# A change to a kernel

A Trainium2 kernel in Tile. Each change is traced through the code before it is run; then its result is given, and at the end why.

## The inputs

From the reference program:

~~~python
D_MODEL = 1024
BATCH = 1
SEQ = 512
DEPTH = 1
HG_HEADS = 8
HG_DK = 128
HG_DV = D_MODEL // HG_HEADS
HG_CHUNK = 32
NSA_HEADS = 8
NSA_GROUPS = 2
NSA_REP = NSA_HEADS // NSA_GROUPS
NSA_DK = 128
NSA_DV = 128
CMP_BLOCK = 32
CMP_STRIDE = 16
CMP_HIDDEN = 128
SLC_BLOCK = 64
SLC_TOPK = 16
WINDOW = 512
Q_BLOCK = 64
FORCE_SCORE = 1e4
REL_BUCKETS = 32
REL_MAX_DIST = 128
N_GROUPS = 4
EXP_PER_GROUP = 8
N_EXPERTS = N_GROUPS * EXP_PER_GROUP
TOPK_IN_GROUP = 2
D_EXPERT = D_MODEL // 2
MOE_BLOCK = 128
ALPHA = (2 * DEPTH) ** 0.25
BETA = (8 * DEPTH) ** -0.25
SPLITS = (HG_HEADS * HG_DK, HG_HEADS * HG_DK, HG_HEADS * HG_DV, HG_HEADS * HG_DV,
          NSA_HEADS * NSA_DK,
          NSA_GROUPS * NSA_DK, NSA_GROUPS * NSA_DV,
          NSA_GROUPS * NSA_DK, NSA_GROUPS * NSA_DV,
          NSA_GROUPS * NSA_DK, NSA_GROUPS * NSA_DV,
          3 * NSA_HEADS, D_MODEL, D_MODEL)
D_IN = sum(SPLITS)
ATTN_HEADS = 8
HEAD_DIM = 64
ATTN_WIDTH = ATTN_HEADS * HEAD_DIM
def setup_inputs(seed=0):
    out = dict(first_inputs(seed))
    for name, value in second_inputs(seed + 1).items():
        if name != "x":
            out[name + "_2"] = value
    return out
def setup_inputs(seed=0):
    import zlib
    import numpy as np
    out = dict(_drawn_inputs(seed))
    spreads = {}
    factors = {'b_in': 5.132,
     'hg_lb_logits': 3.791,
     'hg_norm_w': 4.41,
     'cmp_pos_k': 8.0,
     'cmp_w1_k': 3.522,
     'cmp_b1_k': 8.0,
     'cmp_w2_k': 3.661,
     'cmp_pos_v': 5.787,
     'cmp_b1_v': 8.0,
     'rel_bias': 2.907,
     'router_grp_b': 8.0,
     'router_exp_b': 5.01,
     'norm_mix_g_2': 8.0,
     'norm_ffn_g_2': 5.503,
     'norm_final_g_2': 2.893,
     'b_fgate_2': 8.0,
     'b_router_group_2': 8.0,
     'b_router_expert_2': 8.0}
    for name, (base, spread) in spreads.items():
        noise = np.random.default_rng([zlib.crc32(name.encode()), seed]).standard_normal(out[name].shape)
        drawn = base * np.exp(spread * noise) if base else spread * noise
        out[name] = __import__('jax').numpy.asarray(drawn.astype(out[name].dtype))
    for name, factor in factors.items():
        out[name] = (out[name] * factor).astype(out[name].dtype)
    return out
~~~

## The kernel

This version passes the check below. Parts that the changes do not touch are left out, as marked.

~~~python
import math
from contextlib import ExitStack
import numpy as np
import concourse.bass as bass
import concourse.tile as tile
from concourse import mybir
F32 = mybir.dt.float32
F32R = mybir.dt.float32r
BF16 = mybir.dt.bfloat16
U8 = mybir.dt.uint8
I32 = mybir.dt.int32
AF = mybir.ActivationFunctionType
ALU = mybir.AluOpType
AX = mybir.AxisListType
PSUM = bass.MemoryType.PSUM
DRAM = bass.MemoryType.DRAM
P = 128
T = 512
TB = 4
D = 1024
KC = 8
NH = 8
NE = 32
# ... lines 24 to 26 left out
NQUAD = 8
# ... lines 28 to 40 left out
CAP = 64
# ... lines 42 to 64 left out
def _constants():
# ... lines 66 to 71 left out
    c[:, C_IO64:C_IO64 + CAP] = np.arange(1, CAP + 1)
# ... lines 73 to 78 left out
    c[:, C_THR:C_THR + 7] = CAP * np.arange(1, 8) + 1
    c[:, C_THR + 7] = 1e9
    e = np.arange(NE)
    c[:, C_KR:C_KR + NE] = np.where(e < NS, 1e6, 0.0) - e
    c[0:NE, C_KC] = np.where(e < NS, 1e6, 0.0) - e
    c[0:NE, C_EC] = e
# ... lines 85 to 93 left out
def _ap(t, off, dims):
    return bass.AP(tensor=t.tensor, offset=t.offset + off, ap=[list(t.ap[0])] + [list(d) for d in dims])
def _groups():
# ... lines 97 to 107 left out
    assert n64 == N64 and n32 == NE
    return units
class _Slots:
    def __init__(self):
        self.s = []
        self.n = 0
    def add(self, pool, stack, n, side="left"):
        self.s += [pool(stack, side=side) for _ in range(n)]
    def tile(self, shape, dt, tag=None, name=None, **kw):
        self.n += 1
        return self.s[(self.n - 1) % len(self.s)].tile(shape, dt, tag=tag, name=name, **kw)
class _Tag:
    def __init__(self, pool, tag, bufs):
        self.pool, self.tag, self.bufs = pool, tag, bufs
    def tile(self, shape, dt, tag=None, name=None, **kw):
        return self.pool.tile(shape, dt, tag=self.tag, name=name, bufs=self.bufs)
class _Parts:
    shape = (P, KC, T)
    def __init__(self, t):
# ... lines 127 to 132 stand in the diff
    def tile(self, shape, dt, tag=None, name=None, **kw):
        return self.pool.tile(shape, dt, tag=tag, name=name, bufs=2)
class _Pools:
    def __init__(self, tc):
        self.tc = tc
        self.n = 0
    def __call__(self, stack, bufs=1, side="left", space=None):
        self.n += 1
        kw = {"space": space} if space is not None else {"side": side}
        if space is not DRAM:
            kw["reuse_waits"] = "tile"
        return stack.enter_context(self.tc.tile_pool(name=f"p{self.n}", bufs=bufs, **kw))
def body(tc, I, out, dbg=None):
    nc = tc.nc
    V, S, G, PE, SY = nc.vector, nc.scalar, nc.gpsimd, nc.tensor, nc.sync
    dbg = dbg or {}
    pool = _Pools(tc)
    uid = [0]
    def tl(pl, shape, dt=F32, tag=None, bufs=None):
        uid[0] += 1
        kw = {} if bufs is None else {"bufs": bufs}
        return pl.tile(list(shape), dt, tag=tag, name=f"{tag}_{uid[0]}", **kw)
    def f(ap):
        return ap.bitcast(F32)
    top = ExitStack()
    with top:
        dr = pool(top, space=DRAM)
        modd = tl(dr, [2, 6144], tag="modd")
        skew = tl(dr, [NH, RL], tag="skew")
        skew2 = tl(dr, [NH, P, RL], tag="skew2")
        fdr = tl(dr, [NH, T], tag="fdr")
# ... lines 164 to 169 stand in the diff
        identr = tl(cp, [P, P], F32R, tag="identr")
        tri = tl(cp, [P, 2 * P], BF16, tag="tri")
        epsc = tl(cp, [P, 4], tag="epsc")
        mhalf = tl(cp, [P, 4], tag="mhalf")
        ones32 = tl(cp, [P, 32], tag="ones32")
        one_c = epsc[:, 1:2]
        zero_c = epsc[:, 2:3]
        cols = tl(cp, [P, 114], tag="cols")
        ln1c = tl(cp, [P, 16], tag="ln1c")
        ncols = tl(cp, [P, 68], tag="ncols")
        cact = tl(cp, [P, 16], tag="cact")
        lbc = tl(cp, [P, 24], tag="lbc")
        mod1c = tl(cp, [P, 16], tag="mod1c")
        sc1p = tl(cp, [P, 8], tag="sc1p")
        modx = tl(cp, [P, 4, 16], tag="modx")
        big = pool(top)
        acc_ = tl(big, [P, TB * D], tag="acc")
# ... lines 187 to 189 left out
        lo_ = tl(big, [P, TB * D], F32R, tag="lo")
        h_hi, h_lo = [t.rearrange("p (k t) -> p k t", k=KC) for t in (hi_, lo_)]
        hh, hl = [t.rearrange("p (t d) -> p t d", t=TB) for t in (hi_, lo_)]
        def act(out_, in_, fn, bias=None, scale=1.0, accum=None):
            kw = {} if accum is None else {"accum_out": accum}
            S.activation(out_, in_, fn, bias=zero_c[:in_.shape[0]] if bias is None else bias, scale=scale, **kw)
        def split(hi, lo, src, he=None, le=None):
# ... lines 197 to 200 left out
            (le or V).tensor_tensor(lo, src, f(hi), op=ALU.subtract)
# ... lines 202 to 204 left out
        def row(pl, src_ap, n, tag, bufs=None):
# ... lines 206 to 208 left out
        def modrow(pl, b, i, tag, bufs=None):
# ... lines 210 to 214 left out
        def mm3(o, ah, al, bh, bl, first, last):
            PE.matmul(o, ah, bh, start=first, stop=False)
            PE.matmul(o, ah, bl, start=False, stop=False)
            PE.matmul(o, al, bh, start=False, stop=last)
        def proj_n(o, w, n0, n1, xh, xl, tb):
            t = slice(tb * P, tb * P + P)
            for k in range(KC):
                ah, al = (xh[:, k, t], xl[:, k, t]) if len(xh.shape) == 3 else (xh[:, k, tb, :], xl[:, k, tb, :])
                mm3(o, ah, al, w[0][:, k, n0:n1], w[1][:, k, n0:n1], k == 0, k == KC - 1)
        def proj_t(o, w, c0, xh, xl, m=P):
            for k in range(KC):
                mm3(o[0:m], w[0][:, k, c0:c0 + m], w[1][:, k, c0:c0 + m], xh[:, k, :], xl[:, k, :], k == 0, k == KC - 1)
            return o
        def load_split(wp, src, le=None, width=256, pieces=1, defer=False):
            n = src.shape[1]
# ... lines 230 to 260 left out
        def dump(name, hi, lo):
            if name in dbg:
                with ExitStack() as es:
                    dp = pool(es)
                    for k in range(KC):
                        t_ = tl(dp, [P, T], tag="dbgt")
                        td = t_ if len(hi.shape) == 3 else t_.rearrange("p (t j) -> p t j", t=TB)
                        V.tensor_add(td, f(hi[:, k]), f(lo[:, k]))
                        SY.dma_start(dbg[name][:, k, :], t_)
        def router_w(pl, ws, bs):
            w = tl(pl, [P, KC, 36], tag="rw", bufs=1)
            b = tl(pl, [P, 36], tag="rb", bufs=1)
            for ap, c0, n in ws:
                SY.dma_start(w[:, :, c0:c0 + n], ap.rearrange("(k p) f -> p k f", p=P))
            for ap, c0, n in bs:
                SY.dma_start(b[:, c0:c0 + n], ap.partition_broadcast(P))
            return w, b
        def fold_router(pl, rw, scol, shcol, bank, ln=None):
# ... lines 279 to 281 left out
            t1 = tl(pl, [P, 36], tag="rw1", bufs=1)
            V.memset(ones, 1.0)
            def wide(c):
                return c.unsqueeze(2).to_broadcast([P, KC, 36])
            def total(x):
                V.tensor_reduce(t1, x.rearrange("p k n -> p n k"), axis=AX.X, op=ALU.add)
                o = bank("tr")
                PE.matmul(o[:, 0:36], ones, t1, start=True, stop=True)
# ... lines 290 to 299 left out
            def centre():
                V.scalar_tensor_tensor(wf, total(wf).unsqueeze(1).to_broadcast([P, KC, 36]), -1.0 / D, wf,
# ... lines 302 to 311 left out
        class Route:
            def __init__(self, lgt, bank):
                def t_(shape, tag, dt=F32):
                    return tl(rp, shape, dt, tag="r_" + tag, bufs=1)
                self.lgt, self.bank = lgt, bank
                self.t = {k: t_([P, TB, n], k) for k, n in (("ge", 4), ("og", 4), ("ex", 4), ("sel", 8), ("ae", 8),
                                                            ("o1", 8), ("o2", 8), ("pick", 8), ("wv", NE))}
                c = t_([P, 9, TB], "c")
                self.c = {k: c[:, i] for i, k in enumerate(("gm", "gi", "m1", "i1", "m2", "i2", "gp", "e2", "w1"))}
                self.t4 = t_([P, TB, 4, 8], "t4")
                self.rb = t_([P, TB, NE], "rb", BF16)
            def first_max(self, l, io, n, a, b, m, e, ix, o):
# ... lines 324 to 332 left out
                yield lambda: V.tensor_tensor(e, l, m.unsqueeze(2).to_broadcast(w), op=ALU.is_equal)
                yield lambda: V.tensor_tensor(e, e, io, op=ALU.mult)
                yield lambda: V.tensor_reduce(ix, e, axis=AX.X, op=ALU.min)
                yield lambda: V.tensor_tensor(o, io, ix.unsqueeze(2).to_broadcast(w), op=ALU.is_equal)
            def step(self, a, b):
                n = b - a
                t = self.t
                ts = slice(a, b)
                lg, le = self.lgt[:, ts, 0:4], self.lgt[:, ts, 4:36].rearrange("p t (g e) -> p t g e", g=4)
                ig = cst[:, C_IG:C_IG + 4].unsqueeze(1).to_broadcast([P, n, 4])
                ie = cst[:, C_IE:C_IE + 8].unsqueeze(1).to_broadcast([P, n, 8])
                yield from self.first_max(lg, ig, 4, a, b, "gm", "ge", "gi", "og")
                t4, sel, pick = self.t4[:, ts], t["sel"][:, ts], t["pick"][:, ts]
                og4 = t["og"][:, ts].unsqueeze(3).to_broadcast([P, n, 4, 8])
                yield lambda: V.tensor_tensor(t4, le, og4, op=ALU.mult)
                yield lambda: V.tensor_reduce(sel, t4.rearrange("p t g e -> p t e g"), axis=AX.X, op=ALU.add)
                yield from self.first_max(sel, ie, 8, a, b, "m1", "ae", "i1", "o1")
                yield lambda: V.scalar_tensor_tensor(sel, t["o1"][:, ts], -3e38, sel, op0=ALU.mult, op1=ALU.add)
                yield from self.first_max(sel, ie, 8, a, b, "m2", "ae", "i2", "o2")
                yield lambda: V.tensor_add(pick, t["o1"][:, ts], t["o2"][:, ts])
                yield lambda: V.tensor_tensor(self.rb[:, ts].rearrange("p t (g e) -> p t g e", g=4), og4,
                                              pick.unsqueeze(2).to_broadcast([P, n, 4, 8]), op=ALU.mult)
            def rank(self, a, b):
# ... lines 356 to 358 left out
                for tb in range(a, b):
                    for t2 in range(tb + 1):
                        PE.matmul(o[:, NE * tb:NE * tb + NE], tri[:, 0:P] if t2 == tb else tri[:, P:2 * P], self.rb[:, t2, :],
                                  start=t2 == 0, stop=t2 == tb)
                V.scalar_tensor_tensor(rt[:, ts], o[:, NE * a:NE * b].rearrange("p (t e) -> p t e", t=n), 1.0, self.rb[:, ts],
                                       op0=ALU.add, op1=ALU.mult)
                if "posm" in dbg and b == TB:
                    SY.dma_start(dbg["posm"], rt)
            def sort(self):
                def t_(shape, tag, dt=F32):
                    return tl(rp, shape, dt, tag="s_" + tag, bufs=1)
                o = self.bank("tr")
                for t2 in range(TB):
                    PE.matmul(o[:, 0:NE], tri[:, P:2 * P], self.rb[:, t2, :], start=t2 == 0, stop=t2 == TB - 1)
                for t2 in range(TB):
                    PE.matmul(o[0:NE, NE:NE + 4], self.rb[:, t2, :], tri[:, P:P + 4], start=t2 == 0, stop=t2 == TB - 1)
                u = tl(rp, [P, P], tag="r_t4", bufs=1)
                kr, capx, dg = u[0:NE, 0:NE], u[:, NE:2 * NE], u[0:NE, 2 * NE:2 * NE + NE // 2].bitcast(BF16)
                self.oh, self.capx, self.eo = kr, capx, u[0:1, 3 * NE:4 * NE].bitcast(I32)
                sm = t_([NE, 12], "sm")
                kc, c32, pm, th = sm[:, 0:1], sm[:, 1:2], sm[0:1, 3:4], sm[0:1, 4:12]
                self.pos = sm[:, 2:3]
                yield lambda: V.scalar_tensor_tensor(kr, o[0:NE, 0:NE], float(CAP), cst[0:NE, C_KR:C_KR + NE], op0=ALU.mult, op1=ALU.add)
                yield lambda: V.scalar_tensor_tensor(kc, o[0:NE, NE:NE + 1], float(CAP), cst[0:NE, C_KC:C_KC + 1],
# ... lines 383 to 386 left out
                yield lambda: V.tensor_scalar(dg, ident[0:NE, 0:NE], c32, None, op0=ALU.mult)
                PE.matmul(o[:, 64:64 + NE], tri[0:NE, P:2 * P], dg, start=True, stop=True)
                yield lambda: V.tensor_scalar(capx, o[:, 64:64 + NE], -32.0, None, op0=ALU.add)
                yield lambda: V.tensor_tensor(kr[0:1], o[0:1, 0:NE], capx[0:1], op=ALU.subtract)
# ... lines 391 to 394 left out
            def permute(self, bk, rT, wT):
                oh, eo = self.oh, self.eo
                V.tensor_scalar(oh, cst[0:NE, C_IO64:C_IO64 + NE], self.pos, None, op0=ALU.is_equal)
                for src, dst in ((rt, rT), (self.t["wv"], wT)):
# ... lines 399 to 409 left out
                wp_ = o[:, P:2 * P].rearrange("p (t e) -> p t e", t=TB)
# ... lines 411 to 439 left out
        def weave(*gens):
            gens = list(gens)
            while gens:
                for g in list(gens):
                    st = next(g, None)
                    if st is None:
                        gens.remove(g)
                    else:
                        st()
# ... lines 449 to 452 left out
        def gather_k(o, d, hs, k, tbs, first=True, last=True):
# ... lines 454 to 470 left out
        def late(n, go):
            for _ in range(n):
                yield lambda: None
            yield go
        def local(pl, w):
            return lambda: tl(pl, [P, TB, w], F32R, tag="D"), lambda: tl(pl, [P, KC, w], tag="xT")
        def kept(pl, q):
            def cut(t):
                return t.rearrange("p a (b w) -> p (a b) w", w=4 * CAP)
            return (lambda: cut(tl(pl, [P, KC // 4, T], F32R, tag=f"chi{q % 4}")),
                    lambda: cut(tl(pl, [P, KC // 2, T], tag=f"clo{q % 2}")))
        mcol = [None]
# ... lines 483 to 494 left out
        class Lead:
            def __init__(self, hs, banks, area):
                self.hs, self.area = hs, area
                self.d = area(0)[0]()
                self.o = [b.rearrange("p (k s) -> p k s", k=2) for b in banks]
            def hot(self, a, b):
                onehot(self.d[:, a:b], rt[:, a:b, 0:4], 4)
# ... lines 502 to 508 left out
            def slots(self, bank):
                return self.d, self.xT, slot_weights(self.d, wl, bank("tr"), [(0, 2, CAP), (2, 2, CAP)], rp)
        class Moe:
            def __init__(self, w1, w3, w2, F, wpool, npre, more=0):
                self.w = [w.rearrange("(q b) d f -> q b d f", b=4) for w in (w1, w3, w2)]
                self.we = [w1, w3, w2]
                self.F, self.FC = F, F // P
                self.wpool, self.more = wpool, more
                self.units = _groups()
                self.groups = [g for u in self.units for g in u]
                js = [self.thunks(self.at(*g), wpool, p_, ne=g[1]) for p_, g in enumerate(self.groups)]
                first = [2 * g[1] for g in self.groups]
                nd = [self.FC // 2 * g[1] for g in self.groups]
                self.upto = []
                self.jobs = []
                for p_, j_ in enumerate(js):
                    self.jobs += j_[0:first[p_]]
                    if p_:
                        self.jobs += js[p_ - 1][-nd[p_ - 1]:]
                    self.jobs += j_[first[p_]:-nd[p_]]
                    self.upto.append(len(self.jobs))
                self.jobs += js[-1][-nd[-1]:]
                self.tiles = {}
                self.done = 0
                self.emit(npre)
            def at(self, e0, ne, cap):
                regs = {}
                def get(i, j):
                    if e0 < NS:
                        return self.we[i][e0 + j]
                    if j not in regs:
                        regs[j] = nc.values_load(self.route.eo[0:1, e0 + j:e0 + j + 1], engines=[SY.engine], min_val=0, max_val=NE - 1,
                                                 skip_runtime_bounds_check_because="places are a permutation of the experts")
                    return self.we[i][bass.ds(regs[j], 1)].rearrange("a d f -> (a d) f")
                return get
            def emit(self, n):
                while self.done < min(n, len(self.jobs)):
                    self.jobs[self.done](self.tiles)
                    self.done += 1
            def thunks(self, get, wpool, key, half=1, ne=2):
                def kview(ap):
                    return ap.rearrange("(k p) f -> p k f", p=P)
                def rows2(ap, k0, n):
                    v = ap.rearrange("(a p r) f -> p a r f", p=P, r=2)
                    if n == 1:
                        return v[:, k0 // 2, k0 % 2, :].unsqueeze(1).unsqueeze(1)
                    return v[:, k0 // 2:(k0 + n) // 2]
                def mk(nm, j, s_, shape, parts):
                    def go(d):
                        t = tl(wpool, shape, tag="w")
                        for dst, src in parts:
# ... lines 560 to 563 left out
                F = self.F
# ... lines 565 to 590 left out
            def run(self, hs, acc, grow, side, lead, keep, area, route):
                F, FC = self.F, self.FC
                big_ = F == 512
                es = ExitStack()
                with es:
                    mps = pool(es, space=PSUM)
                    nb = {"m": 1, "gu": 5, "y": 2} if big_ else {"m": 1, "gu": 3, "y": 2, "c": 2}
                    cb = "y" if big_ else "c"
                    def bk(tag):
                        return tl(mps, [P, 512], tag=tag, bufs=nb[tag])
                    mpx = [None]
                    def gather(pmx, wlx, pl, gs, ar):
                        w = P * len(gs)
                        d = ar[0]()[:, :, 0:w]
                        for pp, (e0, ne, cap) in enumerate(gs):
                            onehot(d[:, :, P * pp:P * pp + P], pmx[:, :, e0:e0 + ne], ne, cap)
                        xT = ar[1]()[:, :, 0:w]
                        kb = 512 // w
                        for k2 in range(KC // kb):
                            o = bk("gu").rearrange("p (k s) -> p k s", k=kb)
                            for kk in range(kb):
                                gather_k(o[:, kk], d, hs, kb * k2 + kk, range(TB))
                            place(xT, kb * k2, kb, o, k2)
                        return d, xT, slot_weights(d, wlx, bk("m"), gs, rp if pl is None else pl)
                    def gateup(ga, pp, ws, key, half=1, last=False, mid=None, ne=2):
                        kg = 4 // half
                        d, xT, wsl = ga
                        mp = mpx[0]
                        def spread(DT=None):
                            o = bk("m")
                            for tb in range(TB):
                                PE.matmul(o[:, tb * P:(tb + 1) * P], d[:, tb, P * pp:P * pp + P], identr, start=True, stop=True)
                            if DT is None:
                                DT = tl(mp, [P, T], F32R, tag="DT", bufs=None if half > 1 else 2 if big_ else ND2)
                            S.copy(DT, o)
                            return DT
                        sg = tl(mp, [P, F], tag="sgm")
                        gu = [bk("gu") for _ in range(F // 256)]
                        for i in range(F // 256):
                            for k in range(KC):
                                for j in range(ne):
                                    cap = P // ne
                                    c0 = P * pp + cap * j
                                    w = ws[key, "gu"[i] if big_ else "gu", j, k // kg][:, k % kg // 2]
                                    w = w[:, k % min(kg, 2)] if big_ else w[:, :, k % min(kg, 2), :]
                                    o = gu[i][cap * j:cap * j + cap]
                                    PE.matmul(o if big_ else o.rearrange("p (i f) -> p i f", i=2), xT[:, k, c0:c0 + cap], w,
# ... lines 638 to 640 left out
                        ga_, up_ = gu if big_ else (gu[0][:, 0:F], gu[0][:, F:2 * F])
                        act(sg, ga_, AF.Silu)
                        V.scalar_tensor_tensor(sg, sg, wsl[:, pp:pp + 1], up_, op0=ALU.mult, op1=ALU.mult)
                        return spread if last else spread(), sg
                    def finish(st, ws, key, half=1, le=G, last=False, ne=2):
                        DT, sg = st
                        mp = mpx[0]
                        if last:
                            if not ends:
                                self.wpool.n += (self.kt - self.wpool.n) % len(self.wpool.s)
                            kt = [tl(self.wpool, [P, 4, 512], tag="w").bitcast(F32R) for _ in range(2)]
                            DT = DT(kt[0][:, 0, :])
# ... lines 653 to 655 left out
                        few = half > 1 or big_
                        oT = o[:, 0:F].rearrange("p (k t) -> p k t", k=FC)
                        os_ = [bk("y"), bk("y")]
                        gT = tl(mp, [P, FC, P], tag="gy" if few else "sgm", bufs=1 if few else 2)
# ... lines 660 to 669 left out
                        def scale(n):
                            sl = slice(512 * n, 512 * n + 512)
                            yh, yl = ys[n] = [kt[n][:, 1 + i, :] if last else
                                              tl(mp, [P, 512], F32R, tag=t, bufs=1 if few else NY2) for i, t in enumerate(("yh", "yl"))]
                            yt = tl(mp, [P, 512], tag="sgm") if few and last and n else \
                                tl(mp, [P, 512], tag="gy" if few else "yt", bufs=1 if few else 2)
                            V.tensor_tensor(yt, os_[n], grow[:, sl], op=ALU.mult)
                            split(yh, yl, yt, le=le)
                        def back(o, tb, n, first=True, fin=True):
                            for i in range(2):
                                PE.matmul(o, DT[:, tb * P:(tb + 1) * P], ys[n][i], start=first and i == 0, stop=fin and i == 1)
                        def comb(tb, n):
                            sl = slice(512 * n, 512 * n + 512)
                            o = bk(cb)
                            back(o, tb, n)
                            V.tensor_add(acc[:, tb, sl], acc[:, tb, sl], o)
                        if few and not last:
                            for n in range(2):
                                scale(n)
                                for tb in range(TB):
                                    comb(tb, n)
                            return None
                        for n in range(2):
                            scale(n)
                        if last:
                            ends.append(back)
                            return None
                        def combine():
                            for i in range(2 * TB):
                                comb(i % TB, i // TB)
# ... lines 700 to 731 stand in the diff
                                            return s_[k] if k in s_ else s_.__missing__(k)
# ... lines 733 to 738 stand in the diff
                        self.wpool.add(pool, keep, 1)
                    self.wpool.add(pool, es, self.more, side)
                    mpx[0] = pool(es, bufs=2, side=side)
                    late = [None]
                    self.route = route
                    ng = len(self.groups)
                    held = ng - (1 if big_ else NE2)
                    def down(st, p_):
                        cm = finish(st, self.tiles, p_, le=G if p_ + 1 < ng else V, last=p_ >= held, ne=self.groups[p_][1])
                        if late[0]:
                            late[0]()
                        late[0] = cm
                    st = None
                    p_ = 0
                    for q, gs in enumerate(self.units):
                        for pp, (e0, ne, cap) in enumerate(gs):
                            if p_ == 1:
# ... lines 756 to 761 stand in the diff
                            p_ += 1
                    self.emit(len(self.jobs))
                    down(st, ng - 1)
                    def comb_ends(tb, n, bk, cb):
                        sl = slice(512 * n, 512 * n + 512)
                        o = bk(cb)
                        for i, back in enumerate(ends):
                            back(o, tb, n, i == 0, i + 1 == len(ends))
                        V.tensor_add(acc[:, tb, sl], acc[:, tb, sl], o)
                    return comb_ends
        SC = P ** -0.5
        pa = ExitStack()
        rx = ExitStack()
        wp = pool(rx, side="right")
        ps = pool(pa, space=PSUM)
        BANKS = {"pj": 3, "tr": 2, "up": 1, "o": 2}
        def bank(tag="pj"):
# ... lines 779 to 800 left out
        def ada(which, sc, colt=None):
# ... lines 802 to 805 left out
            SY.dma_start(bt, bass.AP(tensor=bsrc.tensor, offset=bsrc.offset, ap=[[512, 4], [0, 32], [1, 512]]))
# ... lines 807 to 827 left out
            if gain:
                nt = tl(adp, [P, 512], tag="adan")
                nsrc = I[gain][0]
                SY.dma_start(nt[h_], bass.AP(tensor=nsrc.tensor, offset=nsrc.offset, ap=[[512, 2], [0, 32], [1, 512]]))
# ... lines 832 to 845 left out
        def tick(n=1):
            for _ in range(n):
                next(ticks, None)
        def win(c0, n=256):
            w = load_split(wp, I["w_in"][0, :, c0:c0 + n], le=G)
            tick(TK[min(c0, 6664) // 1024])
            return w
        with ExitStack() as es:
# ... lines 854 to 884 left out
            V.tensor_copy(cwide, e[:, 0:8].unsqueeze(2).to_broadcast([P, 8, 32]))
            xn = tl(s0, [P, TB, D], tag="xn")
            xT = o_f
            first = ada0(s0, cwide, b0c)
            for tb in range(TB):
                next(first)
# ... lines 891 to 902 left out
                V.tensor_scalar(xt, xt, mu, rs, op0=ALU.subtract, op1=ALU.mult)
# ... lines 904 to 913 left out
            for c0, pl in ((1024, s0), (0, wp), (2048, wp)):
                lo, hi = [tl(pl, [P, KC, 256], F32R, tag=t, bufs=1 if pl is s0 else 2) for t in ("wlo", "whi")]
                r = tl(wp, [P, KC, 256], tag="raw", bufs=2) if c0 < 2048 else tl(s0, [P, KC, 256], tag="wr")
                pre.append((hi, lo, r, c0))
            acc0 = [bank(), bank(), bank(), bank("up"), bank("o")]
            wi0 = pre[2]
            def fetch(hf, ws):
                for hi, lo, r, c0 in ws:
                    SY.dma_start(r[:, 4 * hf:4 * hf + 4, :], I["w_in"][0, 512 * hf:512 * hf + 512, c0:c0 + 256].rearrange("(k p) f -> p k f", p=P))
            def shift(hf):
                V.tensor_scalar(sc1p[:, 4 * hf:4 * hf + 4], mod1c[:, 8 + 4 * hf:12 + 4 * hf], 1.0, None, op0=ALU.add)
            def parts(k, ws):
                for hi, lo, r, c0 in ws:
                    split(hi[:, k, :], lo[:, k, :], r[:, k, :], le=G)
            def ready(k):
                act(h_hi[:, k, :], xT[:, k, :], AF.Identity, bias=mod1c[:, k:k + 1], scale=sc1p[:, k:k + 1])
                V.tensor_scalar(xT[:, k, :], xT[:, k, :], sc1p[:, k:k + 1], mod1c[:, k:k + 1], op0=ALU.mult, op1=ALU.add)
                V.tensor_tensor(h_lo[:, k, :], xT[:, k, :], f(h_hi[:, k, :]), op=ALU.subtract)
# ... lines 932 to 940 left out
            for _ in range(4):
                next(first)
            fetch(0, pre[:2])
            next(first)
            shift(0)
            with tc.manual_schedule(engines={PE.engine}):
                for k in range(4):
                    ready(k)
                    parts(k, pre[:2])
                    fq(k)
                    for _ in range(2):
                        next(first)
                fetch(0, pre[2:])
                next(first)
                for k in range(4):
                    parts(k, pre[2:])
                    iv(k)
                    if k == 0:
                        next(first)
                shift(1)
                fetch(1, pre)
                for k in range(4, KC):
                    ready(k)
                    parts(k, pre[:2])
                    fq(k)
                for k in range(4, KC):
                    parts(k, pre[2:])
# ... lines 968 to 993 left out
        with ExitStack() as es:
# ... lines 995 to 1006 left out
            def hg_proj(hp):
                c0 = 256 * hp
# ... lines 1009 to 1050 left out
            def hg_head(h, sg, q, g, ve):
# ... lines 1052 to 1093 left out
                for n in range(4):
                    def block(j, i0, w0, kx, qx):
                        PE.matmul(ap_[32 * j:32 * j + 32, n * P + i0:n * P + i0 + w0], kx, qx, start=True, stop=True)
                    for j in range(4):
                        c0 = n * P + 32 * j
                        block(j, 32 * j, 32, kd[:, c0:c0 + 32], qi[:, c0:c0 + 32])
                    for j in range(3):
                        c0 = n * P + 32 * j
# ... lines 1102 to 1134 left out
                t1 = tl(hg, [P, T], tag="t1", bufs=1)
# ... lines 1136 to 1183 left out
        with ExitStack() as es:
# ... lines 1185 to 1324 left out
            def scores(h, br, qs):
# ... lines 1326 to 1328 left out
                pp = tl(ns, [P, 1280], tag="pp", bufs=3)
                mx = tl(ns, [P, 12], tag="nmx", bufs=3)
                for qb in range(4):
# ... lines 1332 to 1335 left out
                    pr = pp[:, POFF[qb]:POFF[qb] + n]
# ... lines 1337 to 1340 left out
                for qb in range(4):
                    n = P * (qb + 1)
                    G.tensor_scalar(pp[:, POFF[qb]:POFF[qb] + n], pp[:, POFF[qb]:POFF[qb] + n],
                                    mx[:, 8 + qb:9 + qb], gate[:, 3 - qb, 3 * h + 1 + br:3 * h + 2 + br],
                                    op0=ALU.mult, op1=ALU.mult)
                return pp
            def values(h, br, pp, op):
                g = h // 4
                for kb in range(4):
                    n = P * (4 - kb)
                    tp = bank("up")
                    for qb in range(kb, 4):
                        PE.transpose(tp[:, P * (qb - kb):P * (qb - kb) + P],
                                     pp[:, POFF[qb] + P * kb:POFF[qb] + P * kb + P], ident)
                    ph, pl_ = [tl(ns, [P, T], F32R, tag=t) for t in ("pth", "ptl")]
                    split(ph[:, 0:n], pl_[:, 0:n], tp[:, 0:n])
                    mm3(op[:, P * kb:T], *[p_[:, kb, P * g:P * g + P] for p_ in vv[br]], ph[:, 0:n], pl_[:, 0:n],
                        br == 0 and kb == 0, False)
            def cmp_scores(h, qs):
# ... lines 1360 to 1369 left out
                V.tensor_tensor(cs, cs, cx[:, 0:4].unsqueeze(2).to_broadcast([P, 4, 32]), op=ALU.subtract)
# ... lines 1371 to 1375 left out
                V.tensor_tensor(cs, cs, cx[:, 8:12].unsqueeze(2).to_broadcast([P, 4, 32]), op=ALU.mult)
# ... lines 1377 to 1386 left out
            for h in range(NH):
# ... lines 1388 to 1390 left out
                for _ in range(FILL[h]):
# ... lines 1392 to 1401 left out
        gx = ExitStack()
        gp = pool(gx)
        rt = tl(rp, [P, TB, NE], tag="rt")
        wl = tl(rp, [P, TB, NE, 2], F32R, tag="wl")
        nex = tl(rp, [P, 2], I32, tag="nex")
        mg_hi, mg_lo = [t.rearrange("p (t k j) -> p k t j", t=TB, k=KC) for t in (hi_, lo_)]
        tx = ExitStack()
# ... lines 1409 to 1416 left out
        with ExitStack() as es:
# ... lines 1418 to 1427 left out
        slots = _Slots()
        slots.add(pool, rx, NA1, "right")
        wp2 = pool(rx, side="right")
        lt = pool(tx, bufs=2, side="right")
# ... lines 1432 to 1440 left out
        for tb in range(TB):
            SY.dma_start(acc[:, tb, :], I["x"][0, tb * P:(tb + 1) * P, :])
        lgt = tl(rp, [P, TB, 36], tag="lgt")
        r1 = Route(lgt, bank)
# ... lines 1445 to 1449 left out
        def W(tb, c0, n=2, o=None):
            o = bank() if o is None else o
            for c in range(c0, c0 + n):
                proj_n(o[:, 256 * (c % 2):256 * (c % 2) + 256], wo[c], 0, 256, mg_hi, mg_lo, tb)
            return o
        def E(tb, c0, o, n=2):
            cs = slice(256 * c0, 256 * (c0 + n))
            y = acc[:, tb, cs]
            t = tl(lt, [P, 512], tag="yo")[:, 0:256 * n]
            V.tensor_tensor(t, o[:, 256 * (c0 % 2):256 * (c0 % 2 + n)], g1[:, cs], op=ALU.mult)
            V.scalar_tensor_tensor(y, y, ALPHA, t, op0=ALU.mult, op1=ALU.add)
            if n == 1 or tb == TB - 1:
                for c in range(c0, c0 + n):
                    V.bn_stats(st1[:, tb, c, :], acc[:, tb, 256 * c:256 * c + 256])
            else:
                V.bn_stats(st1[:, tb, c0 // 2, :], y)
        def A(tb):
            ml[tb] = finish_stats(lt, st1[:, tb] if tb == TB - 1 else st1[:, tb, 0:2], "l2")
        def turn_(tb, c0, n=2):
            if c0 == 0:
                hT[tb] = tl(rows, [P, KC, P], tag="hTr", bufs=1)
            tp = bank("tr")
            for k in range(2 * n):
                kk = 2 * c0 + k
                PE.transpose(tp[:, k * P:(k + 1) * P], acc[:, tb, kk * P:(kk + 1) * P], ident)
            S.copy(hT[tb][:, 2 * c0:2 * c0 + 2 * n, :], tp[:, 0:2 * n * P].rearrange("p (k t) -> p k t", k=2 * n))
# ... lines 1476 to 1480 left out
        def Y(tb):
            y = acc[:, tb, :]
            mu, rs = ml[tb]
            V.scalar_tensor_tensor(y, y, mu, lg_, op0=ALU.subtract, op1=ALU.mult)
# ... lines 1485 to 1492 left out
        def lo_(tb, i=0):
            sl, h2 = los[tb, i]
            yield lambda: V.tensor_tensor(hl[:, tb, sl], h2, f(hh[:, tb, sl]), op=ALU.subtract)
        def H(tb, parts=1):
# ... lines 1497 to 1500 left out
            n = D // parts
            for i in range(parts):
                sl = slice(n * i, n * i + n)
                act(h2[:, sl], acc[:, tb, sl], AF.Identity, bias=nm, scale=rs)
                S.copy(hh[:, tb, sl], h2[:, sl])
                los[tb, i] = sl, h2[:, sl]
            S.mul(acc[:, tb, :], acc[:, tb, :], ALPHA)
        with tc.manual_schedule(engines={V.engine, G.engine, PE.engine}):
# ... lines 1509 to 1511 left out
            E(0, 0, o00)
            E(1, 0, o10)
# ... lines 1514 to 1517 left out
            E(0, 2, o01)
            A(0)
# ... lines 1520 to 1526 left out
            E(1, 2, o11)
            A(1)
# ... lines 1529 to 1533 left out
            weave(lo_(0))
            W(2, 1, 1, o20)
            o21 = W(2, 2, 1)
            E(2, 0, o20)
            B(1)
            turn_(2, 0)
            W(2, 3, 1, o21)
            M(1)
            H(1)
            o30 = W(3, 0, 1)
            E(2, 2, o21)
            A(2)
            weave(lo_(1))
            turn_(2, 2)
            Y(2)
            L(2)
            B(2)
            W(3, 1, 1, o30)
            o31 = W(3, 2, 1)
            E(3, 0, o30)
            M(2)
            H(2)
# ... lines 1556 to 1571 stand in the diff
            weave(r1.step(3, 4), late(9, lambda: weave(lo_(3, 0))), late(15, lambda: weave(lo_(3, 1))))
            r1.rank(3, 4)
            ld.hot(3, 4)
            ld.feed(3, 4, 0, 2)
            weave(r1.sort(), r1.weights(0, 4))
            ld.feed(3, 4, 2)
            ld.end()
            ld1 = ld.slots(bank)
        tx.close()
        wx = ExitStack()
        slots.add(pool, wx, NB1)
        hres = pool(rx, side="right")
        g2 = modrow(hres, 0, 5, "g2")
        moe1.emit(len(slots.s))
        pa.close()
        comb1 = moe1.run((hh, hl), acc, g2, "left", ld1, wx, lambda q: local(gp, 4 * CAP), r1)
        rx.close()
        pb = ExitStack()
        ps = pool(pb, space=PSUM)
        BANKS = {"pj": 2, "tr": 2, "up": 2, "o": 2}
        cx = ExitStack()
        cat = pool(cx, side="right")
        wx2 = ExitStack()
        vp = pool(wx2, side="right")
        v = tl(vp, [P, TB, 512], tag="v2")
        ft = tl(vp, [P, TB, NH], tag="ft")
        wp = pool(wx2, side="right")
        c_hi, c_lo = [_Parts([tl(cat, [P, KC // n, T], F32R, tag=f"{t}{i}") for i in range(n)]) for t, n in (("chi", 4), ("clo", 2))]
        with ExitStack() as es:
            g_hi, g_lo = h_hi, h_lo
            def win2(c0, n=256, **kw):
                return load_split(wp, I["w_in_2"][0, :, c0:c0 + n], width=264, **kw)
            wv = []
            with ExitStack() as e2:
# ... lines 1606 to 1610 left out
                parts = [p_ for w in wv for p_ in w[2]]
# ... lines 1612 to 1623 left out
                def norm(tb):
                    y = acc[:, tb, :]
                    ss[tb] = tl(s3, [P, 2], tag="r1ss")
                    for h_ in halves:
                        V.scalar_tensor_tensor(y[:, h_], y[:, h_], mv[tb], lg_[:, h_], op0=ALU.subtract, op1=ALU.mult)
# ... lines 1629 to 1653 left out
                def low(tb):
                    for n in range(2):
                        gs = [g[:, 4 * n:4 * n + 4, tb * P:(tb + 1) * P] for g in (g_hi, g_lo)]
                        V.tensor_tensor(gs[1], tps[tb][n], f(gs[0]), op=ALU.subtract)
# ... lines 1658 to 1664 left out
                def some(n):
                    for p_ in parts[:n]:
                        p_()
                    del parts[:n]
# ... lines 1669 to 1720 left out
            with ExitStack() as e2:
# ... lines 1722 to 1743 left out
                for c in range(2):
                    wu = win2(1544 + 256 * c)
                    for j in range(2):
# ... lines 1747 to 1761 left out
                        V.scalar_tensor_tensor(dst[:, 16:T], src[:, 16:T], 1.0 / w, u[:, 16:T], op0=ALU.mult, op1=ALU.subtract)
# ... lines 1763 to 1767 left out
                        V.scalar_tensor_tensor(c_lo[:, 4 + g, :], o, bcol(110 + g), f(c_hi[:, 4 + g, :]), op0=ALU.mult, op1=ALU.subtract)
# ... lines 1769 to 1771 left out
            def qk2(hp):
# ... lines 1773 to 1778 left out
                SY.dma_start(fb[hp], bass.AP(tensor=fsrc.tensor, offset=fsrc.offset, ap=[[0, P], [T, 2], [1, T]]))
                for i, sc in enumerate((-0.125, 1.0)):
# ... lines 1781 to 1784 left out
                    V.scalar_tensor_tensor(lo, o, sc, f(hi), op0=ALU.mult, op1=ALU.subtract)
                    r += [hi, lo]
                return r
            def scores2(h, qk):
                qh, ql, kh, kl = qk
                hs = slice(64 * (h % 2), 64 * (h % 2) + 64)
                pp = tl(at, [P, 1280], tag="pp2", bufs=3)
                mx = tl(at, [P, 12], tag="mx2", bufs=3)
                for qb in range(4):
                    n = P * (qb + 1)
                    t = slice(qb * P, qb * P + P)
                    pr = pp[:, POFF[qb]:POFF[qb] + n]
# ... lines 1797 to 1837 left out
        with ExitStack() as es:
# ... lines 1839 to 1869 left out
            def E(tb, c, o):
                if c == 0:
                    ys[tb] = tl(lt, [P, D], tag="y4", bufs=2)
                cs = slice(256 * c, 256 * c + 256)
                x3 = acc[:, tb, cs]
                V.tensor_tensor(ys[tb][:, cs], o[:, 0:256], gtm[:, cs], op=ALU.mult)
                V.tensor_add(x3, x3, ys[tb][:, cs])
                act(scr, x3, AF.Square, accum=ss4[:, tb, c:c + 1])
# ... lines 1878 to 1907 left out
            with tc.manual_schedule(engines={V.engine, G.engine, PE.engine}):
# ... lines 1909 to 1935 left out
                ld = Lead((hh, hl), [bank("up"), bank("up"), bank("o"), bank("o")], lambda q: kept(cat, q))
# ... lines 1937 to 1948 left out
        wpool = _Slots()
# ... lines 1950 to 2006 left out
~~~

## The check

Each version is built for the chip and then run in the instruction-level simulator with its race detector on. The run must end, and the outputs must be finite and agree with the reference within bounds. A version can fail by a data race, a semaphore race, a deadlock, NaN or inf, wrong values, a read of memory that it has not written, or a refusal by the build. The simulator fills memory that was never written with NaN and refuses most reads of bytes that still belong to an earlier tile. Tile gives a tile its slot at its first write; tiles of one tag take their slots in the order in which the code first writes them, while other ready work may be reordered; a deadlock over slots is found when the kernel is built. The race detector takes semaphore waits and drains, with what follows from them, as order. Queue order serves between TensorE's matmuls and transposes, except in the row-tile case below; on another engine it does not order a compute instruction's write after an earlier compute instruction's read, whatever the distance. It also counts as data races, when nothing orders them, two engines on one PSUM bank and 32-partition quadrant, reads included; two matmuls from different row tiles of one tiling mode into one bank and quadrant; and two Pool instructions in which different Q7 cores both read or both write the same 16 partitions, the cores being counted from each operand's start partition. A wait on an engine's compute instruction covers its earlier compute instructions. Most reads of SBUF or PSUM bytes last written under another tensor's name are refused, padding included.

## Change 1, to the kernel above

~~~diff
--- before.py
+++ after.py
@@ -127,6 +127,14 @@
         self.t, self.n = t, KC // len(t)
     def __getitem__(self, ix):
         return self.t[ix[1] // self.n][ix[0], ix[1] % self.n, ix[2] if len(ix) > 2 else slice(None)]
+class _Fixed:
+    def __init__(self, parts):
+        self.parts, self.n = parts, 0
+    def tile(self, shape, dt, tag=None, name=None, **kw):
+        ap = self.parts[self.n % len(self.parts)]
+        self.n += 1
+        names = "abcd"[:len(shape) - 1]
+        return ap.rearrange(f"p ({' '.join(names)}) -> p {' '.join(names)}", **dict(zip(names, shape[1:])))
 class _Two:
     def __init__(self, pool):
         self.pool = pool
@@ -164,6 +172,8 @@
         m1d = tl(dr, [KC, P, T], tag="m1d")
         pmd = tl(dr, [NQUAD, P, 4 * TB], tag="pmd")
         wvd = tl(dr, [NQUAD, P, 8 * TB], tag="wvd")
+        rtd = tl(dr, [P, TB * NE], tag="rtd")
+        wld = tl(dr, [P, TB * NE * 2], tag="wld")
         cp = pool(top)
         cst = tl(cp, [P, C_N], tag="cst")
         ident = cst[:, C_ID:C_ID + P]
@@ -700,32 +710,26 @@
                         return combine
                     ends = []
                     ga = {0: lead}
-                    with ExitStack() as ls:
-                        lw = pool(ls, side=side)
-                        mpx[0] = lw
+                    def left_over(cur, wlt, t1, t2, pm4, wlf, wl4, area_, wp_, pl):
                         n = nc.values_load(nex[0:1, 0:1], min_val=0, max_val=7)
-                        cur = tl(lw, [P, TB, NE], tag="cur")
-                        V.tensor_tensor(cur, rt, route.capx.unsqueeze(1).to_broadcast([P, TB, NE]), op=ALU.subtract)
                         with tc.For_i(0, n, 1) as it:
                             V.tensor_scalar(cur, cur, -float(CAP), None, op0=ALU.add)
-                            t = tl(lw, [P, NQUAD, TB, 4], tag="rep")
+                            t = t1()
                             V.tensor_copy(t, cur.rearrange("p t (a e) -> p a t e", e=4))
                             SY.dma_start(pmd.rearrange("a p c -> p a c"), t.rearrange("p a t e -> p a (t e)"))
-                            t = tl(lw, [P, NQUAD, TB, 8], tag="repw")
+                            t = t2()
                             for tb in range(TB):
-                                V.tensor_copy(t[:, :, tb, :], f(wl[:, tb]).rearrange("p (a e) l -> p a (e l)", e=4))
+                                V.tensor_copy(t[:, :, tb, :], wlt[:, tb].rearrange("p (a e) l -> p a (e l)", e=4))
                             SY.dma_start(wvd.rearrange("a p c -> p a c"), t.rearrange("p a t e -> p a (t e)"))
                             with tc.For_i(0, NQUAD, 1) as iq:
-                                pm4 = tl(lw, [P, TB, 4], tag="pm4")
-                                wlf = tl(lw, [P, TB, 4, 2], tag="wlf")
-                                wl4 = tl(lw, [P, TB, 4, 2], F32R, tag="wl4")
-                                SY.dma_start(pm4.rearrange("p t e -> p (t e)"), pmd[bass.ds(iq, 1)].rearrange("a p c -> (a p) c"))
-                                SY.dma_start(wlf.rearrange("p t e l -> p (t e l)"), wvd[bass.ds(iq, 1)].rearrange("a p c -> (a p) c"))
-                                V.tensor_copy(wl4, wlf)
+                                p4, wf_, w4 = pm4(), wlf(), wl4()
+                                SY.dma_start(p4.rearrange("p t e -> p (t e)"), pmd[bass.ds(iq, 1)].rearrange("a p c -> (a p) c"))
+                                SY.dma_start(wf_.rearrange("p t e l -> p (t e l)"), wvd[bass.ds(iq, 1)].rearrange("a p c -> (a p) c"))
+                                V.tensor_copy(w4, wf_)
                                 for pp in range(2):
-                                    gl = gather(pm4[:, :, 2 * pp:2 * pp + 2], wl4[:, :, 2 * pp:2 * pp + 2, :], lw, [(0, 2, CAP)], local(lw, 2 * CAP))
+                                    gl = gather(p4[:, :, 2 * pp:2 * pp + 2], w4[:, :, 2 * pp:2 * pp + 2, :], pl, [(0, 2, CAP)], area_)
                                     jobs = self.thunks(lambda i, j: self.w[i][bass.ds(iq, 1), 2 * pp + j].rearrange("a d f -> (a d) f"),
-                                                       _Two(lw), "x", 4)
+                                                       wp_, "x", 4)
                                     class Lazy(dict):
                                         def __missing__(s_, k):
                                             jobs.pop(0)(s_)
@@ -733,6 +737,35 @@
                                     ws = Lazy()
                                     st = gateup(gl, 0, ws, "x", 4)
                                     finish(st, ws, "x", 4)
+                    def first():
+                        with ExitStack() as ls:
+                            lw = pool(ls, side=side)
+                            mpx[0] = lw
+                            cur = tl(lw, [P, TB, NE], tag="cur")
+                            V.tensor_tensor(cur, rt, route.capx.unsqueeze(1).to_broadcast([P, TB, NE]), op=ALU.subtract)
+                            left_over(cur, f(wl), lambda: tl(lw, [P, NQUAD, TB, 4], tag="rep"), lambda: tl(lw, [P, NQUAD, TB, 8], tag="repw"),
+                                      lambda: tl(lw, [P, TB, 4], tag="pm4"), lambda: tl(lw, [P, TB, 4, 2], tag="wlf"),
+                                      lambda: tl(lw, [P, TB, 4, 2], F32R, tag="wl4"), local(lw, 2 * CAP), _Two(lw), lw)
+                    def within():
+                        ta, tb_ = [tl(self.wpool, [P, 2048], tag="w") for _ in range(2)]
+                        self.wpool.n -= 2
+                        def part(c0, n, pat, **kw):
+                            return ta[:, c0:c0 + n].rearrange("p (" + pat + ") -> p " + pat, **kw)
+                        cur, wlt = part(0, 128, "t e", t=TB), part(512, 256, "t e l", t=TB, l=2)
+                        SY.dma_start(ta[:, 0:128], rtd)
+                        SY.dma_start(ta[:, 512:768], wld)
+                        V.tensor_tensor(cur, cur, route.capx.unsqueeze(1).to_broadcast([P, TB, NE]), op=ALU.subtract)
+                        t1, t2 = part(128, 128, "a t e", a=NQUAD, t=TB), part(256, 256, "a t e", a=NQUAD, t=TB)
+                        pm4, wlf = part(768, 16, "t e", t=TB), part(784, 32, "t e l", t=TB, l=2)
+                        wl4 = part(816, 32, "t e l", t=TB, l=2).bitcast(F32R)
+                        D_, xT_ = part(1024, 512, "t s", t=TB).bitcast(F32R), tb_[:, 0:1024].rearrange("p (k s) -> p k s", k=KC)
+                        left_over(cur, wlt, lambda: t1, lambda: t2, lambda: pm4, lambda: wlf, lambda: wl4, (lambda: D_, lambda: xT_),
+                                  _Fixed([tb_[:, 1024:1536], tb_[:, 1536:2048]]), None)
+                    if big_:
+                        SY.dma_start(rtd, rt.rearrange("p t e -> p (t e)"))
+                        SY.dma_start(wld, f(wl).rearrange("p t e l -> p (t e l)"))
+                    else:
+                        first()
                     self.kt = 0
                     if big_:
                         self.kt = len(self.wpool.s) - 1
@@ -756,6 +789,9 @@
                                 route.permute(bk, *[tl(mpx[0], [P, 512], tag=t, bufs=1 if big_ else NY2)[0:NE] for t in ("yh", "yl")])
                             if pp == 0 and q:
                                 ga[q] = gather(rt, wl, None, gs, area(q))
+                            if big_ and p_ == ng - 1:
+                                self.emit(self.done + len(self.wpool.s) - 2)
+                                within()
                             self.emit(self.upto[p_])
                             st = gateup(ga[q], pp, self.tiles, p_, last=p_ >= held, ne=ne,
                                         mid=p_ and (lambda st=st, p_=p_: down(st, p_ - 1)))
@@ -1556,16 +1592,17 @@
             turn_(3, 0)
             o32 = W(3, 3, 1)
             E(3, 2, o31, 1)
-            weave(r1.step(0, 3), late(8, lambda: E(3, 3, o32, 1)))
-            A(3)
-            weave(lo_(2))
+            weave(r1.step(0, 3), late(8, lambda: (E(3, 3, o32, 1), A(3))))
             turn_(3, 2)
             L(3)
             Y(3)
             B(3)
             r1.rank(0, 3)
             ld = Lead((hh, hl), [bank("up"), bank("up"), bank("o"), bank()], lambda q: local(gp, 4 * CAP))
+            for _ in range(14):
+                PE.matmul(ld.o[3].rearrange("p k s -> p (k s)"), hh[:, 0, 0:P], hh[:, 0, 512:1024], start=True, stop=True)
             ld.hot(0, 3)
+            weave(lo_(2))
             ld.feed(0, 3)
             M(3)
             H(3, 2)
~~~

### Trace

1. Hunks in order.
 - `_Fixed` returns rearranged slices of given buffers in turn.
 - DRAM tiles `rtd` [P,128] and `wld` [P,256] are added.
 - The leftover loop becomes `left_over(...)`. `first()` runs it as before for the second Moe. `within()` runs it in two weight slots, `ta` and `tb_`, for `big_`.
 - Before the last group, `big_` emits `len(s) - 2` more weight jobs and calls `within()`.
 - In the first route's schedule, `A(3)` moves into the weave, `lo_(2)` moves after `ld.hot(0, 3)`, and 14 matmuls into `ld.o[3]` are added.

2. Layout of `ta` (2048 fp32). `cur` is 0:128, `t1` 128:256 (8·4·4), `t2` 256:512 (8·4·8) and `wlt` 512:768 (4·32·2). `pm4` is 768:784, `wlf` 784:816, `wl4` 816:848 and `D_` 1024:1536 (4·128). In `tb_`, `xT_` is 0:1024 (8·128), and two weight parts of 512 fill the rest. None overlap. `gather` asks `ar[0]()[:, :, 0:w]` with w = 128, which matches both widths.

3. Who writes first? `rtd` and `wld` are stored from `rt` and `wl` at the start of `run`, ahead of `route.permute`, which is called at `p_ == 1`. The loads into `ta` cover exactly `cur` and `wlt`. `t1`, `t2`, `pm4`, `wlf` and `wl4` are written before their reads inside the loop, by `tensor_copy` or a DMA. `D_` and `xT_` are written by `onehot` and `place`. All of them are views of the same tiles, so the names agree, and Tile follows the DRAM dependence through the `dr` tiles.

4. Does the late loop still have the original expert order? It takes `cur` and `wlt` from the saved copies and indexes `self.w[i][bass.ds(iq, 1), 2 * pp + j]` with original indices. `capx` is `u[:, NE:2*NE]`. The printed part of `permute` writes `oh`, which is `u[0:NE, 0:NE]`, and `eo` lies at `3*NE`. Lines 399-409 are left out, but no printed write touches `capx`.

5. Slots, with L the slot count. At `p_ == ng-1`, `done` is at least `upto[ng-2]`. Jobs `done .. done+L-3` replace `done-L .. done-3`, and `ta` and `tb_` replace `done-2` and `done-1`. Are all of those consumed before the loop? By the job order, `upto[ng-2]` holds the gate and up tiles of group ng-2 and the down tiles of ng-3. Their readers are `gateup` of ng-2 and its `mid`, both issued earlier. The down tiles of ng-2 come later in `jobs`, so they sit among the new jobs and are only held. If fewer than L-2 jobs remain, the next two slots hold still older jobs, which are also consumed.

6. After the loop, `self.wpool.n -= 2` sends the next jobs to the slots of `ta` and `tb_`. Their last accessors lie in the loop and come earlier. `n` is back in step, so the `kt` alignment in `finish` lands where it did. No cycle arises here.

7. What lives across the loop in `mpx[0]`? `st` of ng-2 holds one `DT` and one `sgm`. That group is not `last`, because `held = ng - 1`, so `spread()` has already run. `mpx[0]` has `bufs=2`: one slot of each remains, and a `pp` pass needs one `DT` and one `sgm` at a time. `gT` and `yt` use `"gy"` at one buffer, because `few` is true. `gT` is read by the down matmuls before `scale` writes `yt`. `yh` and `yl` are reused only after the four `comb` calls. That suffices.

8. PSUM: "m" 1, "gu" 5 and "y" 2 make 8 banks. Before the loop, `gateup` of ng-2 has read out its `gu` banks, and the last unit's `gather` has placed its output. `late[0]` is None, since `finish` returns None when `few and not last`. No bank is held.

9. Could slot weights deadlock? `left_over` passes `pl=None`, so `slot_weights(..., rp if pl is None else pl)` takes tiles in `rp`. The last unit's `ga[q]` already holds its own there until the `gateup` after the loop. Two must be live together. A single buffer would be a cycle; two would serve. The creation of `rp` and the body of `slot_weights` are left out. Every tile that class `Route` makes in `rp` names `bufs=1` explicitly, which would be needless with a default of one, so two is the likelier reading. This stays open.

10. `_Fixed`: the weight shapes at half 4 hold 512 fp32 if they follow `w[:, k % kg // 2]` and `w[:, k % min(kg, 2)]`, as [P,1,1,512]. The shape lines are left out. The replaced `_Two` gave two buffers of one tag, in the same rotation, so no more than two tiles were ever needed live. Each overwrite is a tracked dependence on `tb_`.

11. `tb_` is first written inside the inner loop. Its slot's earlier readers are before the loop, and all its accessors are inside. `ta` is written before the loop and used in it, as the old `cur` was. Weights already fetched and not yet read stay in their own slots. The emitted jobs may do `values_load` of `eo`, which `permute` wrote earlier.

12. The schedule hunk. `A(3)` follows `E(3, 3, o32, 1)` in one lambda, so its `bn_stats` inputs precede it, and `Y(3)` comes later. `lo_(2)` writes `hl[:, 2]` before `ld.feed(0, 3)` reads it. Its source `h2` dates from `H(2)`, and the printed next `H` comes after. Tags used by `L` and `B` in between are left out.

13. Dummy matmuls: `hh[:, 0, ...]` was written by `H(0)`, since `feed` needs it anyway. The output is 512 fp32, one bank, with K = 128 and no row tiling. Can they spoil the sum? Each has `start=True`, and the accumulation in `feed` must begin with its own start, which clears the bits of the whole bank and quadrants, as the Trainium skill's PSUM page states. Whether a second half in that bank starts or overwrites on clear bits, it then finds clear bits or clears them. The bank's slot comes from "pj", whose older tiles `E(3, ...)` has read. The exact flags are in left-out lines.

14. `first()` keeps its tiles, pool and order; only the `cur` subtraction now precedes nothing it depends on, after `capx` exists.

15. Weighing. The riskiest new access is the loop's reuse of shared tiles while the last group's state is live. Slots close by the `done-2, done-1` count, and `mpx[0]` closes by `bufs=2`. What remains is the unseen buffer count for slot weights in `rp`, which would show as a deadlock at the build. Nothing printed fails, so the forecast is that the version passes.

Verdict before the run: it passes the check (chance of passing: 71 in 100).

### Result

The version deadlocked.

~~~text
DeadlockException: Deadlock detected!
Tile mcol_2108_11924 (needed by I-11925, InstDMACopy from kernel.py::496) is waiting for a slot of tag 'mcol' of pool 'p18' (bufs=1); all of that tag's slots are held by mcol_1002_5960.
Tile wsl_1646_9777 (needed by I-9666, BassTileLoopBlock from kernel.py::715) is waiting for a slot of tag 'wsl' of pool 'p18' (bufs=2); only 1 of that tag's slots is held (by wsl_1627_9608), but this control-flow block can't start until as many are free as its body uses.
If the tiles on a line above must be live at the same time, raise bufs= for their tag or give some of them another tag.
  line 2040, in kernel: with tile.TileContext(nc, schedule_with_timeline_sim=True) as tc:
~~~

## Trying a fix

The second line is the fault: the loop block at line 715 is the outer `For_i` of `left_over`. `within()` passes `None`, so both `pp` passes take `wsl` from the two slots of p18, there `rp`. wsl_1627 is likely the last unit's weights, read by `gateup` after the loop; one slot is free, the two-pass body needs two. Step 9 wrongly let two buffers serve. The `mcol` line, a later DMA's wait, is likely a consequence. The same slip hides in `mpx[0]`: group ng-2 holds one of two `DT` and of two `sgm` slots, which step 7 passed, while each pass takes one. The body can take storage outside these tags. Views of `ta` and `tb_` supply it; finishing ng-2 first would need its down tiles loaded before the loop.

~~~diff
--- before.py
+++ after.py
@@ -136,4 +136,10 @@
         names = "abcd"[:len(shape) - 1]
         return ap.rearrange(f"p ({' '.join(names)}) -> p {' '.join(names)}", **dict(zip(names, shape[1:])))
+class _Over(_Tag):
+    def tile(self, shape, dt, tag=None, name=None, **kw):
+        if tag not in self.tag:
+            return self.pool.tile(shape, dt, tag=tag, name=name, **kw)
+        ap = self.tag[tag][:, 0:math.prod(shape[1:])]
+        return ap if len(shape) == 2 else _Fixed([ap]).tile(shape, dt)
 class _Two:
     def __init__(self, pool):
@@ -760,6 +766,9 @@
                         wl4 = part(816, 32, "t e l", t=TB, l=2).bitcast(F32R)
                         D_, xT_ = part(1024, 512, "t s", t=TB).bitcast(F32R), tb_[:, 0:1024].rearrange("p (k s) -> p k s", k=KC)
+                        mp0 = mpx[0]
+                        mpx[0] = _Over(mp0, {"DT": ta[:, 1536:2048].bitcast(F32R), "sgm": tb_[:, 0:512]}, 1)
                         left_over(cur, wlt, lambda: t1, lambda: t2, lambda: pm4, lambda: wlf, lambda: wl4, (lambda: D_, lambda: xT_),
-                                  _Fixed([tb_[:, 1024:1536], tb_[:, 1536:2048]]), None)
+                                  _Fixed([tb_[:, 1024:1536], tb_[:, 1536:2048]]), _Over(rp, {"wsl": ta[:, 848:1024]}, 1))
+                        mpx[0] = mp0
                     if big_:
                         SY.dma_start(rtd, rt.rearrange("p t e -> p (t e)"))
~~~

The body no longer asks for `wsl`, `DT` or `sgm` slots, so the held ones cannot stop it, and no SBUF is added. `wsl` and `DT` lie in unused columns of `ta`. `sgm` overlays the first half of `xT_`, written only after the matmuls that read it and tracked inside one tile. The risks are the unseen shape and dtype of `wsl`, and a further deadlock, race or stale value in the late loop that this one hid. Chance of passing: 66 in 100.

The patched version was refused by the build.

~~~text
DOES NOT COMPILE: [INTERNAL_ERROR] [NCC_INLA001] Unhandled exception with message: === BIR verification failed ===
Reason: Instruction output is consumed by FP32r matmult I-9703 but is not rounded to FP32r
Instruction: I-9651
Opcode: TensorTensor
Instruction Source: (TensorTensor: I-9651)Source Kernel "kernel:"File "kernel.py",line 763
Output index: 0
Argument AP:
Access Pattern: [[2048,128],[1,128]]
Offset: 0
Memory Location: {w_1641_9647}@SB<0,204768>(128x8192)#Internal DebugInfo: <w_1641_9647||[128, 2048]>
[cut]
~~~

### A second try, on top of the first

The deadlock is gone: that build reached BIR verification, so the first cause held and a second fault, hidden by it, shows. I-9651 is a `TensorTensor` at line 763, [128] columns from offset 0 of w_1641_9647, a tile of [128, 2048]: the subtraction into `cur` in `ta`. I-9703 is a FP32r matmul. `cur` overlaps no F32R part, so the refusal evidently goes by the whole tile: `ta` also holds `D_`, `wl4` and, since the first try, `DT`. The rest of the message is cut. Here the plain F32 writes and the F32R operands get separate tiles. `tb_` has F32 writers too, and those parts total 1056 columns, so a third slot `tr` takes them. Three counts become 3, and `sgm` moves to the freed columns of `ta`.

~~~diff
--- before.py
+++ after.py
@@ -754,6 +754,6 @@
                                       lambda: tl(lw, [P, TB, 4, 2], F32R, tag="wl4"), local(lw, 2 * CAP), _Two(lw), lw)
                     def within():
-                        ta, tb_ = [tl(self.wpool, [P, 2048], tag="w") for _ in range(2)]
-                        self.wpool.n -= 2
+                        ta, tb_, tr = [tl(self.wpool, [P, 2048], tag="w") for _ in range(3)]
+                        self.wpool.n -= 3
                         def part(c0, n, pat, **kw):
                             return ta[:, c0:c0 + n].rearrange("p (" + pat + ") -> p " + pat, **kw)
@@ -764,8 +764,9 @@
                         t1, t2 = part(128, 128, "a t e", a=NQUAD, t=TB), part(256, 256, "a t e", a=NQUAD, t=TB)
                         pm4, wlf = part(768, 16, "t e", t=TB), part(784, 32, "t e l", t=TB, l=2)
-                        wl4 = part(816, 32, "t e l", t=TB, l=2).bitcast(F32R)
-                        D_, xT_ = part(1024, 512, "t s", t=TB).bitcast(F32R), tb_[:, 0:1024].rearrange("p (k s) -> p k s", k=KC)
+                        wl4 = tr[:, 1024:1056].rearrange("p (t e l) -> p t e l", t=TB, l=2).bitcast(F32R)
+                        D_ = tr[:, 0:512].rearrange("p (t s) -> p t s", t=TB).bitcast(F32R)
+                        xT_ = tb_[:, 0:1024].rearrange("p (k s) -> p k s", k=KC)
                         mp0 = mpx[0]
-                        mpx[0] = _Over(mp0, {"DT": ta[:, 1536:2048].bitcast(F32R), "sgm": tb_[:, 0:512]}, 1)
+                        mpx[0] = _Over(mp0, {"DT": tr[:, 512:1024].bitcast(F32R), "sgm": ta[:, 1024:1536]}, 1)
                         left_over(cur, wlt, lambda: t1, lambda: t2, lambda: pm4, lambda: wlf, lambda: wl4, (lambda: D_, lambda: xT_),
                                   _Fixed([tb_[:, 1024:1536], tb_[:, 1536:2048]]), _Over(rp, {"wsl": ta[:, 848:1024]}, 1))
@@ -800,5 +801,5 @@
                                 ga[q] = gather(rt, wl, None, gs, area(q))
                             if big_ and p_ == ng - 1:
-                                self.emit(self.done + len(self.wpool.s) - 2)
+                                self.emit(self.done + len(self.wpool.s) - 3)
                                 within()
                             self.emit(self.upto[p_])
~~~

Every printed writer of `tr` writes F32R: the copy into `w4`, the one-hot and the copy into `DT`; `ta` and `tb_` feed no printed F32R matmul. The three slots held `done-3` to `done-1`, likely gate and up tiles of ng-2, already read, and the slot count returns to step. No SBUF is added. The remaining risk is what the refusal hid: a race or a wrong value in the late loop, the moved schedule or the dummy matmuls. Chance of passing: 66 in 100.

The patched version passed the check.

The patched version builds and passes in the simulator, and was not run on a chip. For the check the patch cures both faults: the late loop takes no `wsl`, `DT` or `sgm` slot, and F32R operands lie in `tr`. Moving `DT` and `sgm` was not run alone, so their shortage is not proven. That the one-hot writes F32R rests on left-out lines. The patch gives up one weight job emitted ahead of the loop.

## Why change 1 failed

The rule that decides the deadlock comes from the message: for tiles first written in its body, a control-flow block can't start until as many of their tag's slots are free as its body uses, up to the tag's `bufs`. A holder whose last read must run after the loop cannot let go before it. Before the change the loop passed its own pool `lw` for slot weights, `DT` and `sgm`, and ran ahead of every group, so nothing held across it shared those tags.

The second fault has its own rule, from the build's verifier: an output consumed by an FP32r matmul must be rounded to FP32r. The first try's refusal names a write to columns that no F32R operand uses, so the rule evidently goes by the whole tile. Before the change `cur`, `wl4` and the one-hot's "D" were separate tiles; one weight slot, `ta`, joined them.

On a chip. The build stops while the instructions are being ordered, so no program exists and nothing reaches a chip.

On a chip. The build stops while the instructions are being ordered, so no program exists and nothing reaches a chip.

The trace in hindsight. Step 9 found the right place, `pl=None` with `ga[q]` live across the loop, but miscounted: "Two must be live together. A single buffer would be a cycle; two would serve." It took the loop's need as one slot at a time.

Step 7 counts in the same way: "one slot of each remains, and a `pp` pass needs one `DT` and one `sgm` at a time". By the message's rule those tags are likely short as well, though the message does not list them and no run tested them alone. Step 15's "`mpx[0]` closes by `bufs=2`" rests on that count.

Step 2 tested `ta` for overlap and step 3 for names. Neither asked whether plain F32 writes may share a tile with F32R matmul operands, and the first try's build refused that. The patched version separates them.

To carry over. When a Tile loop is moved to a point where tiles are live across it, count for each tag the slots held across plus those that the unrolled body uses, up to the tag's `bufs`: the original loop drew `sgm` twice per body from the one-buffer pool `lw` and passed, with nothing held across. By the message, the block starts only when the body's whole need is free at once. When separate tiles are packed into one, keep the F32R matmul operands apart from plain F32 writes, even where the columns do not overlap.
